# A change to a kernel

A Trainium2 kernel in raw Bass. Each change is traced through the code before it is run; then its result is given, and at the end why.

## The inputs

From the reference program:

~~~python
D_MODEL = 1024
BATCH = 1
SEQ = 512
DEPTH = 1
MEM_LEN = 256
HEAD_DIM = 64
ATTN_WIDTH = D_MODEL // 2
N_Q_HEADS = ATTN_WIDTH // HEAD_DIM
N_KV_HEADS = N_Q_HEADS // 4
Q_PER_KV = N_Q_HEADS // N_KV_HEADS
WINDOW = 128
BLOCK = 128
CONV_CH = D_MODEL // 4
CONV_WIDTH = 31
MEM_WIDTH = D_MODEL // 4
N_MEM_HEADS = MEM_WIDTH // HEAD_DIM
MIX_WIDTH = ATTN_WIDTH + CONV_CH + MEM_WIDTH
ROPE_THETA = 500000.0
ROPE_DIM = HEAD_DIM // 4
D_FF = 256 * math.ceil(8 * D_MODEL / 3 / 256)
EPS = 1e-6
Q_COLS = N_Q_HEADS * HEAD_DIM
KV_COLS = N_KV_HEADS * HEAD_DIM
GLU_COLS = 2 * CONV_CH
MQ_COLS = N_MEM_HEADS * HEAD_DIM
IN_COLS = Q_COLS + 2 * KV_COLS + GLU_COLS + MQ_COLS
SPLITS = [Q_COLS, Q_COLS + KV_COLS, Q_COLS + 2 * KV_COLS, Q_COLS + 2 * KV_COLS + GLU_COLS]
DEPTH_2 = 2
N_MIXERS = 2
N_HEADS = 16
N_KV_HEADS_2 = 4
GROUP = N_HEADS // N_KV_HEADS_2
IDX_HEADS = 8
IDX_DIM = 64
TOPK_MAX = 256
Q_BLOCK = 128
ROPE_THETA_2 = 10000.0
CONV_WIDTH_2 = 3
NORM_EPS = 1e-6
def setup_inputs(seed=0):
    out = dict(first_inputs(seed))
    for name, value in second_inputs(seed + 1).items():
        if name != "x":
            out[name + "_2"] = value
    return out
def setup_inputs(seed=0):
    import zlib
    import numpy as np
    out = dict(_drawn_inputs(seed))
    spreads = {}
    factors = {'g_q': 7.972,
     'g_k': 7.877,
     'sinks': 64.0,
     'b_dw': 3.859,
     'g_conv_ln': 2.918,
     'b_conv_ln': 8.0,
     'g_mem': 8.0,
     'g_mq': 8.0,
     'g_mk': 8.0,
     'norm1_g_2': 4.602,
     'norm2_g_2': 7.299,
     'attn_q_norm_g_2': 8.0,
     'attn_k_norm_g_2': 8.0,
     'idx_k_ln_g_2': 8.0,
     'idx_k_ln_b_2': 8.0}
    for name, (base, spread) in spreads.items():
        noise = np.random.default_rng([zlib.crc32(name.encode()), seed]).standard_normal(out[name].shape)
        drawn = base * np.exp(spread * noise) if base else spread * noise
        out[name] = __import__('jax').numpy.asarray(drawn.astype(out[name].dtype))
    for name, factor in factors.items():
        out[name] = (out[name] * factor).astype(out[name].dtype)
    return out
~~~

## The kernel

This version passes the check below. Parts that the changes do not touch are left out, as marked.

~~~python
import numpy as np
import concourse.bass as bass
from concourse import mybir
F32 = mybir.dt.float32
F32R = mybir.dt.float32r
BF16 = mybir.dt.bfloat16
I32 = mybir.dt.int32
ALU = mybir.AluOpType
ACT = mybir.ActivationFunctionType
AX = mybir.AxisListType
T = 512
NF = 22
NEG = -1.0e30
FLOOR = -3.0e38
KB = 1024
# ... lines 16 to 38 left out
    def matmul(self, out, lhsT, rhs, start, stop):
        n = _free(rhs)
        self.columns = n * lhsT.shape[0] / 128
        return (0.417 if lhsT.dtype == F32R else 1.67) * n + 2
    def transpose(self, out, in_, ident):
        self.columns = 128
        return 54.0
    def activation(self, out, in_, func, bias=0.0, scale=1.0, accum_out=None):
        t = 93 + 0.834 * _free(in_)
        for k in (bias, scale):
            if type(k) is not float:
                t += 93
        return t + (93 if accum_out is not None else 0)
    def tensor_tensor(self, out, in0, in1, op):
        if self.kind == "gp":
            if op == ALU.pow:
                return 630 + 160.0 * _free(in0)
            return 150 + 2.11 * _free(in0)
        return 69 + 1.042 * _free(in0)
    def scalar_tensor_tensor(self, out, in0, scalar, in1, op0, op1):
        return 69 + 1.042 * _free(in0) + (0 if type(scalar) is float else 61)
# ... lines 60 to 85 left out
        self.before = line.last.get(thread)
# ... lines 87 to 98 left out
        self.was, self.board.thread = self.board.thread, self.name
# ... lines 100 to 110 left out
class Line:
# ... lines 112 to 118 left out
    def wait(self, *marks):
        _flat(marks, self.held.setdefault(self.thread(), []))
# ... lines 121 to 128 left out
    def do(self, make, *marks):
        return self.add(make, marks, self.sem, 1)
    def go(self, make, *marks):
        self.add(make, marks, None, 0)
    def dma(self, slot, out, in_, *marks):
        return self.add(lambda e: e.dma_start(out, in_), marks, slot.sem, 16)
    def emit(self, engine):
        seen = {}
        for op in self.order:
# ... lines 138 to 143 left out
            if op.sem is not None:
# ... lines 145 to 155 left out
def arrange(board, slack=100.0):
# ... lines 157 to 185 left out
    while left:
# ... lines 187 to 219 left out
        if op.sem is not None:
# ... lines 221 to 235 left out
    def take(self):
        i = self.n % len(self.tiles)
        self.n += 1
        return i, self.tiles[i], list(self.freed[i])
    def give(self, i, *marks):
        self.freed[i] = list(marks)
def two_blocks(nc, d, out_t, stage=99, dbg=None):
# ... lines 243 to 245 left out
    dv = Line(board, nc.alloc_semaphore("dv"), "dv")
    ac = Line(board, nc.alloc_semaphore("ac"), "ac")
    gp = Line(board, nc.alloc_semaphore("gp"), "gp")
    sp = Line(board, nc.alloc_semaphore("sp"), "sp")
    on = lambda name: Thread(board, name)
    base = (nc.sbuf_base + 63) // 64 * 64
    top = [base]
    def keep(name, shape, dtype):
        n = 4
        for s in shape[1:]:
            n *= s
        at = top[0]
        top[0] += (n + 63) // 64 * 64
        return nc.alloc_sbuf_tensor_at("s_" + name, shape, dtype, offset=at)
    X = keep("x", [128, 8, T], F32)
    n_at = top[0]
    NH = keep("nh", [128, 8, T], F32R)
    NL = keep("nl", [128, 8, T], F32R)
    arena = top[0]
    HH = keep("hh", [128, NF, T], F32R)
    HL = keep("hl", [128, NF, T], F32R)
    NRAW, NSPLIT = 4, 3
    RAW = [keep(f"raw{i}", [128, 1024], F32) for i in range(NRAW)]
    WH = [keep(f"wh{i}", [128, 1024], F32R) for i in range(NSPLIT)]
    WL = [keep(f"wl{i}", [128, 1024], F32R) for i in range(NSPLIT)]
# ... lines 271 to 277 stand in the diff
    MOD = keep("mod", [128, 96], F32)
    ones = keep("ones", [128, 1], F32)
    half = keep("mhalf", [128, 64], F32)
# ... lines 281 to 285 left out
    SS = keep("ss", [128, 80], F32)
    RR = keep("rr", [128, 80], F32)
    small = keep("small", [128, 3, 40], F32)
    newt = keep("newt", [128, 32], F32)
# ... lines 290 to 295 left out
    assert top[0] <= 229344, top[0]
    print('left', 229344 - top[0])
    def vec(name, a=0, n=1):
        s = VEC[name][0] + a
        return V[:, s:s + n]
    ident = C[:, 0:128]
    def at(name, shape, dtype, offset):
        return nc.alloc_sbuf_tensor_at("s_" + name, shape, dtype, offset=offset)
    PS = nc.alloc_psum_tensor("ps", [128, 8, 512], F32)
    free = [[] for _ in range(8)]
    def slot(name):
        return Slot(nc.alloc_semaphore(name))
    m_v = sp.dma(slot("io_v"), V[:, :], d["vec"])
# ... lines 309 to 374 left out
    def split_to(number):
        while len(w_ready) <= number and st["prep"] < len(stream):
# ... lines 377 to 386 left out
            else:
# ... lines 388 to 390 left out
                m1 = ac.do(lambda e, raw=raw, s=s, n=n: e.activation(WH[s][:, 0:n], raw[:, 0:n], ACT.Copy),
                           raw_mark[i], was)
                m2 = lo_on["e"].do(lambda e, raw=raw, s=s, n=n: e.tensor_tensor(
                    WL[s][:, 0:n], raw[:, 0:n], f32r(WH[s][:, 0:n]), ALU.subtract), raw_mark[i], m1, was)
# ... lines 395 to 397 left out
    def take(ahead=NSPLIT - 1):
        w = st["used"]
        st["used"] += 1
        prep(w + ahead)
        marks, s = w_ready[w]
        return w, WH[s], WL[s], marks
    def mm3(out, a, b, start, stop, mark=False):
        ah, al = a
        bh, bl = b
# ... lines 407 to 412 stand in the diff
    m_ones = dv.do(lambda e: e.memset(ones[:, :], 1.0))
    m_half = dv.do(lambda e: e.memset(half[:, :], -0.5))
    m_onesq = dv.do(lambda e: e.memset(onesq[:, :], 1.0 / 256))
# ... lines 416 to 424 left out
    m_c_in = sp.dma(slot("cin"), CACT[:, :], d["c"].to_broadcast([128, 1024]))
    m_pos = sp.dma(slot("pos"), posi[:, :], d["pos"])
    class Norm:
# ... lines 428 to 431 left out
        def add(self, m, mark, src=None):
            src = X[:, m, :] if src is None else src
            if m == 0:
                self.acc = ac.do(lambda e: e.activation(ACC[:, :], src, ACT.Square), mark, *acc_free)
                return
            i, t, was = tt.take()
            sq = ac.do(lambda e: e.activation(t[:, :], src, ACT.Square), mark, was)
# ... lines 439 to 444 left out
        def early(self):
            pe.wait(self.acc, m_ones, free[6])
# ... lines 447 to 463 left out
    acc_free = []
    rc_free = []
    rb_free = []
    rb_reads = []
    def spread(mark):
        pe.wait(mark, m_c, free[7])
# ... lines 470 to 476 left out
        free[7] = [m2]
# ... lines 478 to 485 left out
    n_free = []
    h_free = [[]]
    def project(w, bank, xin, rhs_pair, nk=8, beside=None):
        i, wh, wl, marks = w
        pe.wait(marks, free[bank])
        for k in range(nk):
            pe.wait(xin[k])
# ... lines 493 to 500 left out
    def project2(banks, xin):
        units = [take(NSPLIT - 1), take(NSPLIT - 2)]
        for (i, wh, wl, marks), bank in zip(units, banks):
            pe.wait(marks, free[bank])
        for k in range(8):
            pe.wait(xin[k])
# ... lines 507 to 513 left out
    def ffn(xin, post, rmark_fn, tail, norm, beside={}):
        rmark = None
        hm = []
        was = h_free[0]
# ... lines 518 to 557 left out
        for m in range(8):
            bank = 4 + m % 2
            for a, b in ((0, 8), (8, 15), (15, 22)):
                i, wh, wl, marks = take()
                pe.wait(marks, free[bank])
                for k in range(a, b):
                    pe.wait(hm[k])
# ... lines 565 to 628 left out
    def rope(x, C, S, nf, mark, tables, q=None):
# ... lines 630 to 639 left out
        else:
            v1 = t1[:, 0:n].rearrange("p (h f) -> p h f", f=x.shape[2])
            v2 = t2[:, 0:n].rearrange("p (h f) -> p h f", f=x.shape[2])
            f = lambda t: t.unsqueeze(1).to_broadcast([128, x.shape[1], t.shape[1]])
        lo, hi = slice(0, nf), slice(nf, 2 * nf)
        a = (q or dv).do(lambda e: e.tensor_tensor(v1, x, f(C), ALU.mult), mark, tables, w1)
        b = dv.do(lambda e: e.tensor_tensor(v2[..., lo], x[..., hi], f(S[..., lo]), ALU.mult), mark, tables, w2)
        c = dv.do(lambda e: e.tensor_tensor(v2[..., hi], x[..., lo], f(S[..., hi]), ALU.mult), mark, tables, w2)
# ... lines 648 to 651 left out
    def rsqrt(y, x, t, *marks, between=lambda: None):
        yi, xi = y.bitcast(I32), x.bitcast(I32)
        a = dv.do(lambda e: e.tensor_scalar(yi, xi, 1, None, ALU.logical_shift_right), *marks)
        a = dv.do(lambda e: e.tensor_scalar(yi, yi, -1.0, float(0x5F3759DF), ALU.mult, ALU.add), a)
        for _ in range(3):
            between()
            a = dv.do(lambda e: e.tensor_tensor(t, y, y, ALU.mult), a)
            between()
            a = dv.do(lambda e: e.scalar_tensor_tensor(t, t, -0.5, x, ALU.mult, ALU.mult), a)
            between()
            a = dv.do(lambda e: e.scalar_tensor_tensor(y, t, 1.5, y, ALU.add, ALU.mult), a)
        return a
    def head_sums(x, ss, n, mark):
        squares, sums = [], []
        for a in range(0, n, 8):
# ... lines 667 to 670 left out
            s = dv.do(lambda e, a=a, k=k, t=t: e.tensor_reduce(
                ss[:, a:a + k], t[:, 0:k * 64].rearrange("p (h f) -> p h f", f=64), AX.X, ALU.add), sq)
            tt.give(i, s)
            squares.append(sq)
            sums.append(s)
        return squares, sums
    def head_inverse(ss, r, n, sums, between=lambda: None):
        m = dv.do(lambda e: e.tensor_scalar(ss[:, 0:n], ss[:, 0:n], 1.0 / 64, 1e-6, ALU.mult, ALU.add), sums)
        return rsqrt(r[:, 0:n], ss[:, 0:n], newt[:, 0:n], m, between=between)
    def head_rms(x, ss, r, n, mark, between=lambda: None):
        return head_inverse(ss, r, n, head_sums(x, ss, n, mark)[1], between)
# ... lines 682 to 689 stand in the diff
            b = dv.do(lambda e: e.tensor_tensor(lo, src, f32r(hi), ALU.subtract), a, was)
        else:
            a = ac.do(lambda e: e.activation(hi, src, ACT.Copy, scale=scale), mark, was)
            b = dv.do(lambda e: e.scalar_tensor_tensor(lo, src, scale, f32r(hi), ALU.mult, ALU.subtract), a, was)
        if bank is not None:
            free[bank] = [b]
        return [a, b]
# ... lines 697 to 710 left out
    def tables1():
        R = ROPE1
        m = angles(0, 8, C[:, 384:392], R[0], R[1])
        m_rope1.extend([m, with_gain(8, R[0], R[1], vec("gq_r", 0, 16), R[2], R[3], m),
                        with_gain(8, R[0], R[1], vec("gk_r", 0, 16), R[4], R[5], m)])
    def tables2():
        R = ROPE2
        m = angles(1, 32, C[:, 392:424], R[0], R[1])
        m_rope2.extend([m, with_gain(32, R[0], R[1], vec("gq2", 0, 64), R[2], R[3], m),
                        with_gain(32, R[0], R[1], vec("gk2", 0, 64), R[4], R[5], m)])
    ffn(list(xin), True, nn.finish, tail1(n2, "g_mix"), n2, {3: tables1, 6: tables2})
    norm = n2
    def finish():
# ... lines 724 to 726 left out
        sp.wait(ends)
# ... lines 728 to 746 left out
    def softmax_rows(P, heads, nk, read, bias, den, rd, marks, extra=None):
        pm = []
        for h in heads:
            pm.append(ac.do(lambda e, h=h: e.activation(P[:, h, nk], read(h)[0], ACT.Exp, bias=bias[:, h:h + 1],
                                                        accum_out=den[:, h:h + 1], **read(h)[1]), marks))
        return pm
    def normalise(P, heads, nk, rd, mark):
        return [gp.do(lambda e, h=h: e.tensor_scalar(P[:, h, nk], P[:, h, nk], rd[:, h:h + 1], 0.0,
# ... lines 755 to 773 left out
                products.pop(0)()
    kraw = at("kraw", [128, 4, 128], F32, arena + 48 * KB)
    qraw = at("qraw", [128, 4, 512], F32, arena + 40 * KB)
# ... lines 777 to 790 stand in the diff
    MVl = at("mvl", [128, 2, 256], F32R, arena + 38 * KB)
    PTh = [at(f"pth{i}", [128, 512], F32R, arena + (40 + 4 * i) * KB) for i in range(4)]
    PTl = [at(f"ptl{i}", [128, 512], F32R, arena + (42 + 4 * i) * KB) for i in range(4)]
    YH = at("yh", [128, 8, T], F32R, arena + 56 * KB)
    YL = at("yl", [128, 8, T], F32R, arena + 72 * KB)
    memh = at("memh", [128, 8, 256], F32R, arena + 56 * KB)
    meml = at("meml", [128, 8, 256], F32R, arena + 72 * KB)
    CACC = at("cacc", [128, 2, T], F32, arena + 64 * KB)
    CACC2 = at("cacc2", [128, T], F32, arena + 68 * KB)
    CTMP = at("ctmp", [128, T], F32, arena + 84 * KB + 512)
    HPAD = at("hpad", [128, 2, 544], F32, arena + 80 * KB)
    PP = [at(f"pp{i}", [128, 8, 256], F32, n_at + 8 * i * KB) for i in range(3)]
    lo_on["e"] = gp
    was = h_free[0]
    xin1 = list(xin)
    blk = lambda b: slice(b * 128, (b + 1) * 128)
# ... lines 807 to 816 left out
    def conv_steps():
        for j, c in taps:
            w = vec("w_dw", c * 31 + j)
# ... lines 820 to 852 left out
        free[gb] = [a]
# ... lines 854 to 857 left out
        free[ab] = [a]
# ... lines 859 to 867 left out
    def mem_steps():
        for m in range(8):
            g = vec("g_mem", m)
            src = memraw[:, m, :]
# ... lines 872 to 883 left out
    def token_major(groups, banks, xpair, xmarks, nblk, cols, per, beside=None, k=0):
        for u in range(groups):
            i, wh, wl, marks = take()
            pe.wait(marks)
            kk = min(per, 8 - k)
            for q in range(kk):
                pe.wait(xmarks[k])
                w = (wh[:, q * cols:(q + 1) * cols], wl[:, q * cols:(q + 1) * cols])
                for b in range(nblk):
                    if k == 0:
                        pe.wait(free[banks[b]])
# ... lines 895 to 916 left out
    with on("k"):
# ... lines 918 to 921 left out
        m_k = rope(k4, ROPE1[4][:, :, :], ROPE1[5][:, :, :], 8, a, m_rope1)
    m_rmem = []
    def mem_norm():
        pe.wait(macc, m_ones, free[6])
# ... lines 926 to 928 left out
        acc_free[:] = [m]
        a = dv.do(lambda e: e.tensor_scalar(SS[:, 64:66], PS[:, 6, 0:2], 1.0 / 1024, 1e-6, ALU.mult, ALU.add), m)
        free[6] = [a]
        m_rmem[:] = [gp.do(lambda e: e.tensor_tensor(RR[:, 64:66], SS[:, 64:66], half[:, 0:2], ALU.pow), a, m_half)]
    with on("mem"):
        mem_norm()
    with on("rmq"):
# ... lines 936 to 938 left out
    n_free[:] = [mq_]
    with on("q"):
        qm = []
        for b in range(4):
            a = ac.do(lambda e, b=b: e.activation(qraw[:, b, :], PS[:, b, :], ACT.Copy, scale=rc[:, b:b + 1]), mq_, was)
# ... lines 944 to 947 left out
    def memb(k, b):
        s = slice(b * 128, (b + 1) * 128)
        return memh[:, k, s], meml[:, k, s]
    with on("q"):
        sq, sums = head_sums(qraw[:, :, :].rearrange("p b n -> p (b n)"), SS[:, 0:32], 32, qm)
        m_q = rope(q4, ROPE1[2][:, :, :], ROPE1[3][:, :, :], 8, [qm, sq], m_rope1)
    token_major(2, (6, 7), memb, mem_m, 2, 512, 2)
    with on("rq"):
# ... lines 956 to 975 stand in the diff
    def mkv_out():
        for b in range(2):
            r = RR[:, 64 + b:65 + b]
            mkm.append(ac.do(lambda e, b=b, r=r: e.activation(mkraw[:, b, :], PS[:, 6 + b, 0:256], ACT.Copy, scale=r),
                             mm_, m_rmem, n_free))
            mvm.append(two_parts(MVh[:, b, :], MVl[:, b, :], PS[:, 6 + b, 256:512], mm_, was, scale=r, bank=6 + b))
    def mk_norm():
        m_rmk = head_rms(mkraw[:, :, :].rearrange("p b n -> p (b n)"), SS[:, 56:64], rmk, 8, mkm)
# ... lines 984 to 993 stand in the diff
    for i in range(3):
        pp.give(i, n_free)
    t_bank = Ring([4, 5])
    o_bank = Ring([6, 7])
    small_free = [[], [], []]
    sinks = vec("sinks", 0, 8)
# ... lines 1000 to 1005 stand in the diff
    s_bank = Ring([0, 1])
    def new_step():
        st_ = Step()
        st_.s, st_.pi, st_.was_p = pp.take()
        st_.P = PP[st_.pi]
        st_.o = st_.s % 3
        st_.small = lambda j, n: small[:, st_.o, 8 * j:8 * j + n]
        st_.ms = {}
        return st_
    def window(n):
        st_ = new_step()
        P = st_.P
        k0 = 0 if n == 0 else (n - 1) * 128
        c0 = 128 if n == 0 else 0
        nk = slice(c0, 256)
        mx, nm, den, rd, sk = (st_.small(j, 8) for j in range(5))
        st_.pm = [None, None]
        def soft(g):
            def f():
                hs = slice(4 * g, 4 * g + 4)
                tops = []
                for i in range(4):
                    e_ = 4 * g + i
                    m = dv.do(lambda e, i=i, e_=e_: e.tensor_tensor_reduce(
                        P[:, e_, nk], PS[:, 2 * g + i // 2, i % 2 * 256 + c0:i % 2 * 256 + 256], C[:, 128 + c0:384],
                        rq[:, n * 8 + 2 * i + g:n * 8 + 2 * i + g + 1], FLOOR, ALU.add, ALU.max, mx[:, e_:e_ + 1]),
                        st_.ms[2 * (i | 1) + g], m_rq8, m_c, st_.was_p, small_free[st_.o])
# ... lines 1033 to 1037 left out
                pm = softmax_rows(P, range(4 * g, 4 * g + 4), nk, lambda h: (P[:, h, nk], {}), nm, den, rd, b)
# ... lines 1039 to 1041 left out
                st_.pm[g] = normalise(P, range(4 * g, 4 * g + 4), nk, rd, c)
                small_free[st_.o] = [small_free[st_.o] if g else None, st_.pm[g][-1]]
            return f
        def score(i):
            def f():
                pe.wait(kT, qT[i])
                for g in range(2):
# ... lines 1049 to 1059 stand in the diff
                if first:
                    st_.ob = o_bank.take()[1]
                bank_t = t_bank.take()[1]
                m = transposes(bank_t, [(P[:, 4 * g + i, c * 128:(c + 1) * 128], i * 128) for i in range(4)], st_.pm[g])
                if g == 1 and last:
                    pp.give(st_.pi, m)
                    p_last.append(m)
                k, kk, pw = pt.take()
                parts = two_parts(PTh[kk][:, :], PTl[kk][:, :], PS[:, bank_t, :], m, pw, bank=bank_t)
                ob = st_.ob
                def product():
                    pe.wait(parts, vm)
                    if first:
                        pe.wait(free[ob])
                    kb = n - 1 + c
                    m = mm3(PS[:, ob, :], (Vh[:, kb, :], Vl[:, kb, :]), (PTh[kk][:, :], PTl[kk][:, :]),
                            first, last, mark=True)
                    pt.give(k, m)
                    if last:
                        rows = slice(64 * g, 64 * g + 64)
                        src = PS[rows, ob, :].rearrange("p (i t) -> p i t", i=4)
                        ym[n].append(two_parts(YH[rows, 0:4, blk(n)], YL[rows, 0:4, blk(n)], src, m, mem_used,
# ... lines 1082 to 1085 left out
        st_.scores = [score(i) for i in range(4)]
        st_.softs = [soft(0), soft(1)]
        st_.turns = [turn(g, c, c == chunks[0], c == chunks[-1]) for g in range(2) for c in chunks]
        return st_
    def memory_step(n):
        st_ = new_step()
# ... lines 1092 to 1094 left out
        nk = slice(0, 256)
        def rest():
# ... lines 1097 to 1099 left out
            a = dv.do(lambda e: e.tensor_reduce(mx, PS[:, b0:b0 + 2, :].rearrange("p a (h k) -> p (a h) k", k=256),
                                                AX.X, ALU.max), list(st_.ms.values()), small_free[st_.o])
            a = dv.do(lambda e: e.scalar_tensor_tensor(pair(nm), pair(mx), -1.0, rgp, ALU.mult, ALU.mult), a, m_rmq8)
            pm = []
            for h in range(4):
                j = h % 2 * 2 + h // 2
                pm.append(ac.do(lambda e, h=h, j=j: e.activation(
                    P[:, h, :], PS[:, b0 + j // 2, j % 2 * 256:j % 2 * 256 + 256], ACT.Exp, bias=nm[:, j:j + 1],
                    scale=r[:, h:h + 1], accum_out=den[:, h:h + 1]), a, st_.was_p))
                free[b0 + j // 2] = [pm[-1]]
            c = dv.do(lambda e: e.reciprocal(rd, den), pm)
            st_.pm = normalise(P, range(4), nk, rd, c)
            small_free[st_.o] = [st_.pm[-1]]
        def score(p):
# ... lines 1114 to 1128 stand in the diff
                if c == 0:
                    st_.ob = o_bank.take()[1]
                    st_.pts = []
                bank_t = t_bank.take()[1]
                m = transposes(bank_t, [(P[:, h, blk(c)], h * 128) for h in range(4)], st_.pm)
                if c == 1:
                    pp.give(st_.pi, m)
                    p_last.append(m)
                k, kk, pw = pt.take()
                parts = two_parts(PTh[kk][:, :], PTl[kk][:, :], PS[:, bank_t, :], m, pw, bank=bank_t)
# ... lines 1139 to 1142 left out
                def product():
                    pe.wait(mvm, free[ob])
                    for p in range(2):
                        for c in range(2):
                            k, kk, parts = pts[c]
                            pe.wait(parts)
                            m = mm3(PS[:, ob, p * 256:p * 256 + 256], (MVh[:, c, blk(p)], MVl[:, c, blk(p)]),
# ... lines 1150 to 1153 left out
                    for g in range(2):
                        rows = slice(64 * g, 64 * g + 64)
                        src = PS[rows, ob, :].rearrange("p (a t) -> p a t", a=2)[:, :, g * 128:g * 128 + 128]
                        ym[4 + n].append(two_parts(YH[rows, 6:8, blk(n)], YL[rows, 6:8, blk(n)], src, m,
# ... lines 1158 to 1160 left out
        st_.scores = [score(0), score(1)]
        st_.softs = [rest]
        st_.turns = [turn(0), turn(1)]
        return st_
    def conv_norm_mean():
        pe.wait(conv_m, m_onesq, free[2])
# ... lines 1167 to 1175 left out
        free[2] = [a]
        return sq
    def conv_norm_var(sq):
        pe.wait(free[2])
# ... lines 1180 to 1187 left out
        free[2] = [a]
        return gp.do(lambda e: e.tensor_tensor(rc[:, :], rv[:, :], half[:, 0:4], ALU.pow), a, rc_free)
    def conv_out(mark):
        pe.wait(mark, m_c, free[3])
# ... lines 1192 to 1204 left out
        free[3] = [a]
# ... lines 1206 to 1209 left out
    def go_through(st_, name):
# ... lines 1211 to 1213 left out
        for i, f in enumerate(st_.softs):
            with on(f"x{name}{i}"):
                f()
        for i, f in enumerate(st_.turns):
            g = i * len(st_.softs) // len(st_.turns)
            with on(f"t{name}{g}"):
                f()
            with on(f"p{name}{g}"):
# ... lines 1222 to 1224 left out
    with on("mq"):
# ... lines 1226 to 1231 left out
    with on("mk"):
# ... lines 1233 to 1237 left out
    conv_all.extend(conv_m)
    with on("cn"):
        sq = conv_norm_mean()
        mark = conv_norm_var(sq)
        conv_out(mark)
    for n in range(4):
        go_through(memory_step(n), f"m{n}")
# ... lines 1245 to 1250 stand in the diff
    ymarks.update({k: [ym[4 + n] for n in range(4)] for k in (6, 7)})
    ymarks.update({k: ym_conv for k in (4, 5)})
    def out_projection(A, B, marks, korder, tail, norm):
        for m_ in range(8):
            bank = 4 + m_ % 2
            i, wh, wl, wm = take()
            pe.wait(wm, free[bank])
            for n, k in enumerate(korder):
                if m_ == 7 and n == 7:
                    norm.early()
                pe.wait(marks[k])
                c = k * 128
                mk = mm3(PS[:, bank, :], (wh[:, c:c + 128], wl[:, c:c + 128]), (A[:, k, :], B[:, k, :]),
# ... lines 1264 to 1267 left out
    def tail_add(norm, gname):
        def tail(m, bank, mark):
# ... lines 1270 to 1273 left out
            xin[m] = times_g(m, gname, a, [n_free, p_last])
# ... lines 1275 to 1296 left out
    def modulated(norm, l, half_):
# ... lines 1298 to 1300 left out
        def low(m, i, t, n, h):
            lo = dv.do(lambda e: e.tensor_tensor(NL[:, m, :], t[:, :], f32r(NH[:, m, :]), ALU.subtract),
                       n, h, n_free)
            xin[m] = [h, lo]
            tt.give(i, h, lo)
        for m in range(8):
# ... lines 1307 to 1310 left out
            h = ac.do(lambda e, m=m, t=t, A=A, B=B: e.activation(NH[:, m, :], t[:, :], ACT.Identity,
                                                                 bias=B, scale=A), a, m_mod, n_free)
            n = gp.do(lambda e, t=t, A=A, B=B: e.tensor_scalar(t[:, :], t[:, :], A, B, ALU.mult, ALU.add), a, h, m_mod)
            x_read[m] = [x_read[m], a]
            if late is not None:
# ... lines 1316 to 1318 left out
        free[7] = [a]
    def tail2(norm, l, part, out=False):
        def tail(m, bank, mark):
# ... lines 1322 to 1325 left out
            if norm is not None:
                norm.add(m, a)
                x_read[m] = [norm.acc if m < 7 else norm.last[2]]
        return tail
# ... lines 1330 to 1339 stand in the diff
    MK = at("mk", [128, 1152], BF16, arena + 48 * KB + 4608)
    q2raw = at("q2raw", [128, 2, 4, 512], F32, arena + 56 * KB)
# ... lines 1342 to 1349 stand in the diff
    wiraw = at("wiraw", [128, 4, 8], F32, arena + 86 * KB)
    kih = at("kih", [128, T], F32R, cact_at)
    kil = at("kil", [128, T], F32R, cact_at + 2 * KB)
    OH, OL = NH, NL
    lo_on["e"] = gp
    was = h_free[0]
# ... lines 1356 to 1358 left out
    with on("kk"):
        for b in range(4):
            kim.append(ac.do(lambda e, b=b: e.activation(kiraw[:, b, 0:64], PS[:, 4 + b, 256:320], ACT.Copy),
                             m_kk, was))
            wim.append(ac.do(lambda e, b=b: e.activation(wiraw[:, b, :], PS[:, 4 + b, 320:328], ACT.Copy,
                                                         scale=float(8 ** -0.5 * 64 ** -0.5)), was))
            k2m.append(ac.do(lambda e, b=b: e.activation(k2raw[:, b, :], PS[:, 4 + b, 0:256], ACT.Copy), was))
            free[4 + b] = [k2m[-1]]
    m_qi = token_major(4, (0, 1, 2, 3), nxb, xin, 4, 512, 2)
    with on("ki"):
# ... lines 1369 to 1371 left out
        full4 = lambda v: v.unsqueeze(2).to_broadcast([128, 4, 64])
        over4 = lambda v: v.unsqueeze(1).to_broadcast([128, 4, 64])
# ... lines 1374 to 1377 left out
        c = dv.do(lambda e: e.tensor_tensor(ki, ki, full4(s4), ALU.subtract), a)
# ... lines 1379 to 1384 left out
        a = dv.do(lambda e: e.tensor_tensor(ki, ki, over4(vec("ig", 0, 64)), ALU.mult), a, m_v)
        a = dv.do(lambda e: e.tensor_tensor(ki, ki, over4(vec("ib", 0, 64)), ALU.add), a)
        a = rope(kiraw[:, :, 0:64].unsqueeze(2), R[0][:, :, :], R[1][:, :, :], 32, a, m_rope2)
        m_ki = dv.do(lambda e: e.tensor_copy(kiraw[:, :, 64:128], kiraw[:, :, 0:64]), a)
    with on("k2"):
        m_rk2 = head_rms(k2raw[:, :, :].rearrange("p b n -> p (b n)"), SS[:, 0:16], RR[:, 0:16], 16, k2m)
        k16 = k2raw[:, :, :].rearrange("p b (h f) -> p (b h) f", f=64)
        m_k2 = []
        for a_ in range(0, 16, 8):
            a = dv.do(lambda e, a_=a_: e.tensor_tensor(
                k16[:, a_:a_ + 8, :], k16[:, a_:a_ + 8, :],
                RR[:, a_:a_ + 8].unsqueeze(2).to_broadcast([128, 8, 64]), ALU.mult), m_rk2, k2m)
            b_ = a_ // 4
            v4 = k2raw[:, b_:b_ + 2, :].rearrange("p b (h f) -> p b h f", f=64)
            m_k2.append(rope(v4, R[4][:, b_:b_ + 2, :], R[5][:, b_:b_ + 2, :], 32, a, m_rope2))
    qim = []
    for b in range(4):
        with on(f"qi{b}"):
            a = ac.do(lambda e, b=b: e.activation(qiraw[:, b, :], PS[:, b, :], ACT.Copy), m_qi, was)
            free[b] = [a]
            qim.append(rope(qiraw[:, b, :].rearrange("p (h f) -> p h f", f=64), R[0][:, b, :], R[1][:, b, :], 32,
                            a, m_rope2, gp))
    with on("ki"):
# ... lines 1408 to 1427 stand in the diff
    mk_m = {}
    idx_done = []
    it = Ring([at(f"it{i}", [128, T], F32, arena + (40 + 2 * i) * KB) for i in range(4)])
    def index(b):
        nk = (b + 1) * 128
        o = off[b]
# ... lines 1434 to 1444 stand in the diff
                          ms, tw, was)
                free[bank] = [a]
                w = wiraw[:, b, h:h + 1]
                if h == 0:
                    m1 = dv.do(lambda e, t=t, w=w, o=o, nk=nk: e.tensor_scalar(
                        SC[:, o:o + nk - 128], t[:, 0:nk - 128], w, None, ALU.mult), a, wim, was)
                    m2 = dv.do(lambda e, t=t, w=w, o=o, nk=nk: e.scalar_tensor_tensor(
                        SC[:, o + nk - 128:o + nk], t[:, nk - 128:nk], w, C[:, 256:384], ALU.mult, ALU.add), a, m_c)
                    m = [m1, m2]
                else:
                    m = dv.do(lambda e, t=t, w=w, o=o, nk=nk: e.scalar_tensor_tensor(
                        SC[:, o:o + nk], t[:, 0:nk], w, SC[:, o:o + nk], ALU.mult, ALU.add), a, m)
                it.give(i, m)
        i_last.append(ms)
        idx_done.append(m)
        with on(f"top{b}"):
            row = SC[:, o:o + nk]
            e8 = SS[:, 8 * b:8 * b + 8]
            for _ in range(16):
                m = dv.do(lambda e: e.max(e8, row), m, m_k2)
                m = dv.do(lambda e: e.match_replace(row, e8, row, FLOOR), m)
            mk_m[b] = dv.do(lambda e: e.tensor_scalar(MK[:, o:o + nk], row, 0.5 * FLOOR, NEG, ALU.is_gt,
# ... lines 1467 to 1469 left out
    def queries(hf):
# ... lines 1471 to 1473 left out
        for b in range(4):
            with on(f"q{hf}{b}"):
                a = ac.do(lambda e, b=b, hf=hf, banks=banks: e.activation(q2raw[:, hf, b, :], PS[:, banks[b], :],
                                                                          ACT.Copy), mq2, was)
# ... lines 1478 to 1483 left out
        with on(f"q{hf}r"):
# ... lines 1485 to 1494 left out
    n_free[:] = [m_vv]
    v2m = []
# ... lines 1497 to 1502 stand in the diff
        with on(f"qT{c}"):
# ... lines 1504 to 1510 stand in the diff
        pt.give(i, q2_done[i // 2 * 4:i // 2 * 4 + 4])
    pp = Ring([0, 1])
    for i in range(2):
        pp.give(i, ki_done, k2_done, qi_done, idx_done)
# ... lines 1515 to 1528 stand in the diff
        p = g // 2
        s, pi, was_p = pp.take()
        P = P2[pi]
        o = s % 2
        mx, nm, den, rd = (small2[:, o, 4 * j:4 * j + 4] for j in range(4))
        mask = C[:, 256:384] if b == 0 else MK[:, off[b]:off[b] + nk]
        a = []
        for i in range(4):
            col = b * 8 + 2 * i + g % 2
            r = q2r[:, p, col:col + 1]
            m = dv.do(lambda e, i=i, r=r: e.tensor_tensor_reduce(
                P[:, i, 0:nk], PS[:, i, 0:nk], mask, r, FLOOR, ALU.add, ALU.max, mx[:, i:i + 1]),
                ms[i], m_rq2, mk_m.get(b), was_p, small_free[o])
# ... lines 1542 to 1544 left out
        pm = [ac.do(lambda e, i=i: e.activation(P[:, i, 0:nk], P[:, i, 0:nk], ACT.Exp, bias=nm[:, i:i + 1],
                                                accum_out=den[:, i:i + 1]), a) for i in range(4)]
        c = dv.do(lambda e: e.reciprocal(rd, den), pm)
        out = [gp.do(lambda e, i=i: e.tensor_scalar(P[:, i, 0:nk], P[:, i, 0:nk], rd[:, i:i + 1], 0.0,
# ... lines 1549 to 1552 left out
    def values2(b, g, st_):
# ... lines 1554 to 1557 left out
        for c in range(b + 1):
            with on(f"t{b}{g}"):
                tb, bank_t, _ = t_bank.take()
                m = transposes(bank_t, [(P[:, i, blk(c)], i * 128) for i in range(4)], pm)
# ... lines 1562 to 1564 left out
                parts = two_parts(PT2h[kk][:, :], PT2l[kk][:, :], PS[:, bank_t, :], m, pw, bank=bank_t)
            with on(f"p{b}{g}"):
                pe.wait(parts, v2m)
                if c == 0:
                    pe.wait(free[bank_o])
                m = mm3(PS[:, bank_o, :], (v2h[:, c, blk(p)], v2l[:, c, blk(p)]), (PT2h[kk][:, :], PT2l[kk][:, :]),
                        c == 0, c == b, mark=True)
                pt.give(k, m)
        with on(f"p{b}{g}"):
            rows = slice(64 * (g % 2), 64 * (g % 2) + 64)
            src = PS[rows, bank_o, :].rearrange("p (i t) -> p i t", i=4)
            om[b].append(two_parts(OH[rows, 4 * p:4 * p + 4, blk(b)], OL[rows, 4 * p:4 * p + 4, blk(b)], src, m, n_free,
                                   bank=bank_o))
    for b in range(4):
        for g in range(4):
            with on(f"s{b}{g}"):
                ms = scores2(b, g)
# ... lines 1582 to 1587 stand in the diff
    h_free[0] = [m]
    if stage <= 4:
        return finish()
# ... lines 1591 to 1597 left out
    ZH = at("zh", [128, 8, T], F32R, arena)
    ZL = at("zl", [128, 8, T], F32R, arena + 16 * KB)
    ZP = [at(f"zp{i}", [128, 514], F32, arena + (32 + 3 * i) * KB) for i in range(2)]
    was = h_free[0]
# ... lines 1602 to 1604 left out
    for c in range(8):
# ... lines 1606 to 1611 left out
        a = ac.do(lambda e, t=t: e.activation(t[:, :], PS[:, 0, :], ACT.Copy), mc, tw)
        free[0] = [a]
        Z = ZP[c % 2]
        a = dv.do(lambda e, t=t, Z=Z: e.tensor_tensor(Z[:, 2:514], PS[:, 1, :], t[:, :], ALU.mult), a, mu, zfree[c % 2], was)
        free[1] = [a]
        w = [vec("conv_w", c * 3 + j) for j in range(3)]
# ... lines 1618 to 1624 left out
        free[2] = [a]
# ... lines 1626 to 1639 left out
    K, N = w.shape
    return np.ascontiguousarray(w.reshape(K // 128, 128, N // 128, 128).transpose(2, 1, 0, 3)).reshape(N // 128, 128, K)
def _tout(w, per, np):
    K, N = w.shape
    return np.ascontiguousarray(w.reshape(8 // per, per, 128, N).transpose(0, 2, 1, 3)).reshape(8 // per, 128, per * N)
def layout(inputs, np):
# ... lines 1646 to 1686 left out
    rows = lambda v: np.broadcast_to(v.reshape(1, -1), (128, v.size))
    one = np.ones(16, np.float32)
# ... lines 1689 to 1739 left out
~~~

## The check

Each version is built for the chip and then run in the instruction-level simulator with its race detector on. The run must end, and the outputs must be finite and agree with the reference within bounds. A version can fail by a data race, a semaphore race, a deadlock, NaN or inf, wrong values, a read of memory that it has not written, or a refusal by the build. The simulator fills memory that was never written with NaN and refuses most reads of bytes that still belong to an earlier tile.

## Change 1, to the kernel above

~~~diff
--- before.py
+++ after.py
@@ -271,7 +271,9 @@
     V = keep("vec", [128, NVEC], F32)
     C = keep("cst", [128, NCST], F32)
     tt = Ring([keep(f"t{i}", [128, T], F32) for i in range(4)])
+    acc_at = top[0]
     ACC = keep("acc", [128, T], F32)
+    rb_at = top[0]
     RB = keep("rb", [128, T], F32)
     cact_at = top[0]
     CACT = keep("cact", [128, 1024], F32)
@@ -407,6 +409,12 @@
         pe.go(lambda e: e.matmul(out, ah, bh, start=start, stop=False))
         pe.go(lambda e: e.matmul(out, ah, bl, start=False, stop=False))
         f = lambda e: e.matmul(out, al, bh, start=False, stop=stop)
+        if mark:
+            return pe.do(f)
+        pe.go(f)
+    def mm2(out, s, b, mark=True):
+        pe.go(lambda e: e.matmul(out, s, b[0], start=True, stop=False))
+        f = lambda e: e.matmul(out, s, b[1], start=False, stop=True)
         if mark:
             return pe.do(f)
         pe.go(f)
@@ -682,8 +690,26 @@
     def transposes(bank, parts, *marks):
         pe.wait(list(marks), m_c, free[bank])
         for src, col in parts:
-            m = pe.do(lambda e, src=src, col=col: e.transpose(PS[0:src.shape[1], bank, col:col + 128], src, ident))
+            if src.shape[1] == 64:
+                src = src.unsqueeze(1).to_broadcast([128, 2, 64])
+            m = pe.do(lambda e, src=src, col=col: e.transpose(PS[:, bank, col:col + 128], src, ident))
         return m
+    ROWS = (slice(0, 64), slice(64, 128))
+    def stacked(S, bank, mark, was=None, scale=None):
+        out = []
+        for g in range(2):
+            r, o = ROWS[g], ROWS[1 - g]
+            k = 1.0 if scale is None else scale[r, :]
+            a = ac.do(lambda e, g=g, r=r, k=k: e.activation(S[g][r], PS[r, bank, :], ACT.Copy, scale=k), mark, was)
+            if scale is None:
+                b = dv.do(lambda e, g=g, r=r, o=o: e.tensor_tensor(S[g][o], PS[r, bank, :], f32r(S[g][r]),
+                                                                   ALU.subtract), a, was)
+            else:
+                b = dv.do(lambda e, g=g, r=r, o=o, k=k: e.scalar_tensor_tensor(
+                    S[g][o], PS[r, bank, :], k, f32r(S[g][r]), ALU.mult, ALU.subtract), a, was)
+            out += [a, b]
+        free[bank] = [b]
+        return out
     def two_parts(hi, lo, src, mark, was=None, scale=None, bank=None):
         if scale is None:
             a = ac.do(lambda e: e.activation(hi, src, ACT.Copy), mark, was)
@@ -777,14 +803,12 @@
     mqraw = at("mqraw", [128, 4, 256], F32, arena + 50 * KB)
     mkraw = at("mkraw", [128, 2, 256], F32, n_at + 24 * KB)
     memraw = at("memraw", [128, 8, 256], F32, arena)
-    qTh = at("qth", [128, 4, T], F32R, arena)
-    qTl = at("qtl", [128, 4, T], F32R, arena + 8 * KB)
-    kTh = at("kth", [128, T], F32R, arena + 16 * KB)
-    kTl = at("ktl", [128, T], F32R, arena + 18 * KB)
-    mqTh = at("mqth", [128, 2, T], F32R, arena + 20 * KB)
-    mqTl = at("mqtl", [128, 2, T], F32R, arena + 24 * KB)
-    mkTh = at("mkth", [128, 2, 256], F32R, arena + 28 * KB)
-    mkTl = at("mktl", [128, 2, 256], F32R, arena + 30 * KB)
+    qS = at("qs", [128, 8, T], F32R, arena)
+    kH = [at(f"kh{g}", [128, T], F32R, arena + (16 + 2 * g) * KB) for g in range(2)]
+    kL = [at("kl0", [128, T], F32R, rb_at), at("kl1", [128, T], F32R, n_at + 30 * KB)]
+    mqS = at("mqs", [128, 4, T], F32R, arena + 20 * KB)
+    mkH = at("mkh", [128, 4, 256], F32R, arena + 28 * KB)
+    mkL = at("mkl", [128, 4, 256], F32R, n_at + 26 * KB)
     Vh = at("vh", [128, 4, 128], F32R, arena + 32 * KB)
     Vl = at("vl", [128, 4, 128], F32R, arena + 34 * KB)
     MVh = at("mvh", [128, 2, 256], F32R, arena + 36 * KB)
@@ -956,20 +980,23 @@
         m_rq = head_inverse(SS[:, 0:32], rq, 32, sums)
         m_rq8 = dv.do(lambda e: e.tensor_scalar(rq, rq, 0.125, None, ALU.mult), m_rq)
     with on("k"):
-        m = transposes(4, [(kraw[:, b, :], b * 128) for b in range(4)], m_k)
+        kT = []
+        for g in range(2):
+            m = transposes(4 + g, [(kraw[:, b, 64 * g:64 * g + 64], b * 128) for b in range(4)], m_k)
+            kT.append(two_parts(kH[g][:, :], kL[g][:, :], PS[:, 4 + g, :], m, [was, rb_free, n_free],
+                                scale=vec("gk_n"), bank=4 + g))
         kT_turn = m
-        kT = two_parts(kTh[:, :], kTl[:, :], PS[:, 4, :], m, was, scale=vec("gk_n"), bank=4)
     qT = []
     qwas = [was, mem_m]
     with on("q"):
         for c in range(4):
             m = transposes(c, [(qraw[:, b, blk(c)], b * 128) for b in range(4)], m_q)
-            qT.append(two_parts(qTh[:, c, :], qTl[:, c, :], PS[:, c, :], m, qwas, scale=vec("gq_n"), bank=c))
+            qT.append(stacked([qS[:, 2 * c, :], qS[:, 2 * c + 1, :]], c, m, qwas, scale=vec("gq_n")))
     raw_done = [m]
     mqT, mkT = [], []
     def mq_turn(p):
         m = transposes(4 + p, [(mqraw[:, b, blk(p)], b * 128) for b in range(4)], mqm)
-        mqT.append(two_parts(mqTh[:, p, :], mqTl[:, p, :], PS[:, 4 + p, :], m, was, scale=vec("gmq"), bank=4 + p))
+        mqT.append(stacked([mqS[:, 2 * p, :], mqS[:, 2 * p + 1, :]], 4 + p, m, was, scale=vec("gmq")))
         raw_done.append(m)
     mkm, mvm = [], []
     m_mk = []
@@ -984,10 +1011,13 @@
         m_mk.append(dv.do(lambda e: e.tensor_tensor(mk8, mk8, rmk.unsqueeze(2).to_broadcast([128, 8, 64]),
                                                     ALU.mult), m_rmk))
     def mk_turn():
-        bank = t_bank.take()[1]
-        m = transposes(bank, [(mkraw[:, b, blk(p)], p * 256 + b * 128) for p in range(2) for b in range(2)], m_mk)
-        mkT.append(two_parts(mkTh[:, :, :], mkTl[:, :, :], PS[:, bank, :].rearrange("p (a n) -> p a n", a=2), m,
-                             was, scale=vec("gmk"), bank=bank))
+        for p in range(2):
+            bank = t_bank.take()[1]
+            m = transposes(bank, [(mkraw[:, b, p * 128 + g * 64:p * 128 + g * 64 + 64], g * 256 + b * 128)
+                                  for g in range(2) for b in range(2)], m_mk)
+            mkT.append(two_parts(mkH[:, 2 * p:2 * p + 2, :], mkL[:, 2 * p:2 * p + 2, :],
+                                 PS[:, bank, :].rearrange("p (a n) -> p a n", a=2), m,
+                                 [was, n_free], scale=vec("gmk"), bank=bank))
         p_last.append(m)
     pt = Ring([0, 1, 2, 3])
     pp = Ring([0, 1, 2])
@@ -1000,6 +1030,7 @@
     m_ns = dv.do(lambda e: e.tensor_scalar(nsink[:, :], sinks, -1.0, None, ALU.mult), m_v)
     class Step:
         pass
+    kl_last = [None, None, None]
     ym = [[] for _ in range(8)]
     p_last = []
     mem_used = []
@@ -1049,11 +1080,10 @@
                     bank = 2 * g + i // 2
                     if i % 2 == 0:
                         pe.wait(free[bank])
-                    rows = slice(64 * g, 64 * g + 64)
                     a = i % 2 * 256
-                    st_.ms[2 * i + g] = mm3(
-                        PS[:, bank, a + c0:a + 256], (qTh[rows, i, blk(n)], qTl[rows, i, blk(n)]),
-                        (kTh[rows, k0:(n + 1) * 128], kTl[rows, k0:(n + 1) * 128]), True, True, mark=True)
+                    st_.ms[2 * i + g] = mm2(PS[:, bank, a + c0:a + 256], qS[:, 2 * i + g, blk(n)],
+                                            (kH[g][:, k0:(n + 1) * 128], kL[g][:, k0:(n + 1) * 128]))
+                    kl_last[g] = st_.ms[2 * i + g]
             return f
         def turn(g, c, first, last):
             def f():
@@ -1114,15 +1144,14 @@
             def f():
                 if p == 0:
                     st_.b0 = 2 * (s_bank.take()[1])
-                pe.wait(mqT[p], mkT[0])
+                pe.wait(mqT[p], mkT[p])
                 for g in range(2):
                     bank = st_.b0 + g
                     if p == 0:
                         pe.wait(free[bank])
-                    rows = slice(64 * g, 64 * g + 64)
-                    st_.ms[2 * p + g] = mm3(
-                        PS[:, bank, p * 256:p * 256 + 256], (mqTh[rows, p, blk(n)], mqTl[rows, p, blk(n)]),
-                        (mkTh[rows, p, :], mkTl[rows, p, :]), True, True, mark=True)
+                    st_.ms[2 * p + g] = mm2(PS[:, bank, p * 256:p * 256 + 256], mqS[:, 2 * p + g, blk(n)],
+                                            (mkH[:, 2 * p + g, :], mkL[:, 2 * p + g, :]))
+                    kl_last[2] = st_.ms[2 * p + g]
             return f
         def turn(c):
             def f():
@@ -1245,6 +1274,8 @@
     if dbg:
         ends = [sp.dma(slot("dbg"), dbg["yh"], f32r(YH[:, :, :]), ym, ym_conv)]
         sp.wait(ends)
+    rb_free[:] = [kl_last[0]]
+    p_last.extend(kl_last[1:])
     norm = Norm()
     korder = (0, 1, 2, 3, 6, 7, 4, 5)
     ymarks = {k: [ym[n] for n in range(4)] for k in range(4)}
@@ -1330,10 +1361,9 @@
     if stage <= 3:
         return finish()
     modulated(norm, 0, 0)
-    q2h = at("q2h", [128, 8, T], F32R, arena)
-    q2l = at("q2l", [128, 8, T], F32R, arena + 16 * KB)
-    k2h = at("k2h", [128, 2, T], F32R, arena + 32 * KB)
-    k2l = at("k2l", [128, 2, T], F32R, arena + 36 * KB)
+    q2S = at("q2s_", [128, 16, T], F32R, arena)
+    k2H = [at(f"k2h{g}", [128, T], F32R, arena + (32 + 2 * g) * KB) for g in range(4)]
+    k2L = [at(f"k2l{g}", [128, T], F32R, o) for g, o in enumerate((cact_at, cact_at + 2 * KB, rb_at, acc_at))]
     v2h = at("v2h", [128, 4, 256], F32R, arena + 40 * KB)
     v2l = at("v2l", [128, 4, 256], F32R, arena + 44 * KB)
     SC = at("sc", [128, 1152], F32, arena + 48 * KB)
@@ -1342,8 +1372,7 @@
     PT2h = [at(f"pt2h{i}", [128, 512], F32R, arena + (56 + 4 * i) * KB) for i in range(4)]
     PT2l = [at(f"pt2l{i}", [128, 512], F32R, arena + (58 + 4 * i) * KB) for i in range(4)]
     P2 = [at(f"pp2{i}", [128, 4, 512], F32, arena + (72 + 8 * i) * KB) for i in range(2)]
-    qih = at("qih", [128, 4, T], F32R, arena)
-    qil = at("qil", [128, 4, T], F32R, arena + 8 * KB)
+    qiS = at("qis", [128, 8, T], F32R, arena)
     qiraw = at("qiraw", [128, 4, 512], F32, arena + 72 * KB)
     k2raw = at("k2raw", [128, 4, 256], F32, arena + 80 * KB)
     kiraw = at("kiraw", [128, 4, 128], F32, arena + 84 * KB)
@@ -1408,20 +1437,13 @@
         m = transposes(0, [(kiraw[:, b, :], b * 128) for b in range(4)], m_ki)
         kiT = two_parts(kih[:, :], kil[:, :], PS[:, 0, :], m, mod_marks, bank=0)
         ki_done = m
-    kT2 = []
-    with on("k2"):
-        for p in range(2):
-            bank = 1 + p
-            m = transposes(bank, [(k2raw[:, b, blk(p)], b * 128) for b in range(4)], m_k2)
-            kT2.append(two_parts(k2h[:, p, :], k2l[:, p, :], PS[:, bank, :], m, was, bank=bank))
-        k2_done = m
     qiT = []
     qi_done = []
     for c in range(4):
         with on(f"qiT{c}"):
             bank = (3, 0, 1, 2)[c]
             m = transposes(bank, [(qiraw[:, b, blk(c)], b * 128) for b in range(4)], qim)
-            qiT.append(two_parts(qih[:, c, :], qil[:, c, :], PS[:, bank, :], m, was, bank=bank))
+            qiT.append(stacked([qiS[:, 2 * c, :], qiS[:, 2 * c + 1, :]], bank, m, was))
             qi_done.append(m)
     off = {1: 0, 2: 256, 3: 640}
     i_last = []
@@ -1434,11 +1456,9 @@
         for h in range(8):
             g = h % 2
             bank = g * 2 + h // 2 % 2
-            rows = slice(64 * g, 64 * g + 64)
             with on(f"is{b}"):
                 pe.wait(qiT[h // 2], kiT, free[bank])
-                ms = mm3(PS[:, bank, 0:nk], (qih[rows, h // 2, blk(b)], qil[rows, h // 2, blk(b)]),
-                         (kih[rows, 0:nk], kil[rows, 0:nk]), True, True, mark=True)
+                ms = mm2(PS[:, bank, 0:nk], qiS[:, h, blk(b)], (kih[:, 0:nk], kil[:, 0:nk]))
             with on(f"iv{b}"):
                 i, t, tw = it.take()
                 a = ac.do(lambda e, t=t, bank=bank, nk=nk: e.activation(t[:, 0:nk], PS[:, bank, 0:nk], ACT.Relu),
@@ -1497,6 +1517,13 @@
     for b in range(4):
         with on(f"v{b}"):
             v2m.append(two_parts(v2h[:, b, :], v2l[:, b, :], PS[:, b, 0:256], m_vv, [was, idx_done], bank=b))
+    kT2 = []
+    with on("k2"):
+        for g in range(4):
+            m = transposes(4 + g, [(k2raw[:, b, 64 * g:64 * g + 64], b * 128) for b in range(4)], m_k2)
+            kT2.append(two_parts(k2H[g][:, :], k2L[g][:, :], PS[:, 4 + g, :], m, [was, i_last, rb_free, acc_free],
+                                 bank=4 + g))
+        k2_done = m
     qT2 = []
     q2_done = []
     for c in range(8):
@@ -1504,7 +1531,7 @@
             bank = 4 + c % 4
             m = transposes(bank, [(q2raw[:, c // 4, b, blk(c % 4)], b * 128) for b in range(4)],
                            q2m[4 * (c // 4):4 * (c // 4) + 4])
-            qT2.append(two_parts(q2h[:, c, :], q2l[:, c, :], PS[:, bank, :], m, [was, i_last], bank=bank))
+            qT2.append(stacked([q2S[:, 2 * c, :], q2S[:, 2 * c + 1, :]], bank, m, [was, i_last]))
             q2_done.append(m)
     pt = Ring([0, 1, 2, 3])
     for i in range(4):
@@ -1515,14 +1542,13 @@
     small_free = [[], []]
     def scores2(b, g):
         nk = (b + 1) * 128
-        rows = slice(64 * (g % 2), 64 * (g % 2) + 64)
         p = g // 2
         ms = []
-        pe.wait(kT2[p])
+        pe.wait(kT2[g])
         for i in range(4):
             pe.wait(qT2[4 * p + i], free[i])
-            ms.append(mm3(PS[:, i, 0:nk], (q2h[rows, 4 * p + i, blk(b)], q2l[rows, 4 * p + i, blk(b)]),
-                          (k2h[rows, p, 0:nk], k2l[rows, p, 0:nk]), True, True, mark=True))
+            ms.append(mm2(PS[:, i, 0:nk], q2S[:, 8 * p + 2 * i + g % 2, blk(b)],
+                          (k2H[g][:, 0:nk], k2L[g][:, 0:nk])))
         return ms
     def softmax2(b, g, ms):
         nk = (b + 1) * 128
@@ -1582,6 +1608,8 @@
             with on(f"x{b}{g}"):
                 cur = softmax2(b, g, ms)
             values2(b, g, cur)
+    rb_free[:] = ms
+    acc_free[:] = ms
     norm = Norm()
     m = out_projection(OH, OL, {k: [om[b] for b in range(4)] for k in range(8)}, tuple(range(8)), tail2(norm, 0, 2), norm)
     n_free[:] = [m]
~~~

### Trace

1. The diff, hunk by hunk.
 - `acc_at` and `rb_at` record offsets; no bytes are added.
 - `mm2` issues two matmuls in place of three.
 - `transposes` doubles a 64-column source with a broadcast; `stacked` is new.
 - Mixer 1 layout: `qS`, `kH`, `kL`, `mqS`, `mkH`, `mkL`. `kL[0]` lies on RB; `kL[1]` and `mkL` lie in the NH/NL area.
 - Key turns use banks 4 and 5; query turns use `stacked`; `mk_turn` takes `t_bank` twice.
 - `kl_last` is new; window and memory scores use `mm2`; `rb_free` and `p_last` are updated.
 - Mixer 2: `q2S`, `k2H`, `k2L`, `qiS`. The `k2` turn moves behind the index and V work, to banks 4 to 7. `rb_free` and `acc_free` are set to `ms` at the end.

2. Arithmetic of `mm2`. For g=0, `S[0]` holds hi in rows 0-63 and lo in rows 64-127; for g=1 these are swapped. The product with `b[0]` over 128 rows is hi·kh + lo·kh only if both halves of `b[0]` hold the same key. The second matmul adds hi·kl + lo·kl. The sum has all the old terms plus lo·lo. Do both halves hold the same key? The source `kraw[:, b, 64g:64g+64]`, repeated twice, gives 128 stationary columns, so output partitions j and 64+j get the same column. The index keys are already doubled by `tensor_copy(kiraw[:, :, 64:128], kiraw[:, :, 0:64])`. The algebra closes.

3. Gains. `two_parts` scales with a [128,1] `vec("gk_n")`. The old code applied that column to two heads in rows 0-63 and 64-127, and the new g=0 tile needs head 0's gain in the upper half. The old single g_k per head dimension serves both heads, so the column must be periodic; `gmk` likewise. `stacked` uses `scale[r, :]` with PSUM rows r, so each query head keeps its own rows.

4. Indices. Window i=3, g=1 reads `qS[:, 7]`, written by c=3 as `qS[:, 2*c+1]`. Memory p=1, g=0 reads `mqS[:, 2]` and `mkH[:, 2]`; `mk_turn` p=1 writes slots 2:4 from columns 128+64g, with g*256 as the slot column. Index h=5 reads `qiS[:, 5]`, which is c=2, g=1, as the old rows and `h // 2` did. Mixer 2, g=3, i=2 gives 8+4+1=13, that is c=6, upper half; `k2H[3]` comes from columns 192:256, the old p=1 upper rows. All match.

5. Legality in `stacked`. The Vector op reads `PS[r]` and `S[g][r]` and writes `S[g][o]`. Its one PSUM input, one SBUF input and pointer scalar start at r, so the SBUF starts agree. The output starts at 0 or 64, another quadrant; the Trainium skill's held model covers an output whose quadrant changes and only delays the instruction. The broadcast transpose source has dim 0 as partitions, then [0,2],[1,64]; a later dim is an element step, and step 0 on a read is expressible. Whether the builder's `transpose` checks the rank of its source cannot be seen; the element count is 128 and the output is [128,128].

6. PSUM inside `stacked`. Can a1 on Scalar overlap b0 on Vector in one bank? a1 reads rows 64-127 and b0 rows 0-63: different quadrants, which the Trainium skill's PSUM page says may be accessed together. a0 and b0 are ordered by `a`, a1 and b1 too. `free[bank] = [b]` names b1 only. b0 precedes b1 in the same thread on Vector, whose queue is strict FIFO, and b0 waited on a0. All four reads are covered.

7. Accumulation bits. In the window, bank 2g+i//2 gets i even in columns 0-255 and i odd in 256-511. The second group's start clears bits over the bank, but the first group's two matmuls were already issued. Data stays. Memory banks fill with p=0 then p=1 in the same way.

8. Bytes of mixer 1. `qS` 8·2 KB: arena 0-16. `kH` 16-20, `mqS` 20-28, `mkH` 28-32, `Vh` from 32. In the n area PP takes 0-24, `mkraw` 24-26, `mkL` 26-30, `kL[1]` 30-32. No overlap. `qS` over `memraw` waits `qwas`, which holds `mem_m`.

9. The n area. `kL[1]` and `mkL` wait `n_free`, set by `n_free[:] = [mq_]` before both sites. Is the later overwrite by `times_g` ordered after the reads? `kl_last[1]` and `kl_last[2]` are last in build order, though the arranger may move threads. Yet `p_last` gets a mark from every window's g=1 last transposes, which follow that step's softmax, which waits its scores; each memory step's c=1 turn does likewise. The overwrite is ordered for every step.

10. RB. `kL[0]` waits `rb_free`. Is every earlier reader of RB in that list at this point? The lines that fill `rb_free` and `rb_reads` are left out, as are the conv gate lines. Does `conv_out` write RB while `kL[0]` lives? It waits `free[3]` and ends `free[3] = [a]`; its body is left out too. `spread` uses bank 7, so `conv_out` is not shown calling it. The printed lines show no writer of RB in this span. The next RB write belongs to the norm after the out projection, whose matmuls wait all `ym`, so it follows every window score.

11. Banks and waits in mixer 1. The second key transpose uses bank 5 and waits `free[5]`; `mq_turn(1)` then waits the new free mark. `kT_turn = m` is the g=1 transpose, the later read of `kraw`, so it covers both. Two `t_bank` takes in `mk_turn` each go through `transposes`, which waits the bank. `mkT` now has two entries and `score` waits `mkT[p]`.

12. Mixer 2 bytes. `q2S` is 16·2 KB: arena 0-32; `k2H` 32-40; `v2h` at 40. `qiS` 0-16 is overwritten by `q2S` with `i_last`. `k2L[0]` and `k2L[1]` replace `kih` and `kil`, whose last matmuls for b=1,2,3 are in `i_last`. `k2L[2]` waits `rb_free`, `k2L[3]` waits `acc_free`, last set beside the ACC read by PE.

13. The moved `k2` turn. `k2raw` occupies 80-84 KB. P2 covers 72-88 KB, but `pp.give(i, ki_done, k2_done, ...)` runs after the new `k2_done`, so its first writes wait. PT2 at 56-72 KB does not touch it. `kT2` is defined before `scores2` runs. Banks 4-7 go through `free`, and the marks point only to ops built earlier, so no cycle forms.

14. End of mixer 2. ACC is rewritten by `norm.add(0)`, after the m=0 projection, which waits every `om[b]`; each came from scores of all g. `rb_free[:] = ms` and `acc_free[:] = ms` add the last g=3 marks.

15. Weighing. No printed line shows a fault. The riskiest new access is `kL[0]` on RB: its write is guarded by `[was, rb_free, n_free]`, and its reads end before the out projection completes. What remains is whether hidden RB users respect this (a race first, else wrong values), and a smaller risk of a builder refusal on the broadcast transpose. The forecast is a pass.

Verdict before the run: it passes the check (chance of passing: 76 in 100).

### Result

The version was refused by the build.

~~~text
AssertionError: matmul: the stationary operand (lhsT) lowers to [[512, 128], [0, 2], [1, 64]], which must be a [K, M] pattern with exactly one free dimension (got 3 dims including the partition dim); slice or rearrange lhsT so its free dims merge (the compiler back end: "RHS AP can only have one free dimension")
  line 759, in finish: @block.tensor
  line 761, in _: pe.emit(e)
  line 143, in emit: i = op.make(engine)
  line 695, in <lambda>: m = pe.do(lambda e, src=src, col=col: e.transpose(PS[:, bank, col:col + 128], src, ident))
~~~

## Trying a fix

The message refuses the stationary operand of `e.transpose`. `[512, 128]` is its partition dimension, a row of 512 elements, which fits `kraw` (4·128) and `mkraw` (2·256) alike. `[0, 2], [1, 64]` comes from the change's `src.unsqueeze(1).to_broadcast([128, 2, 64])`: a zero step and a unit step never merge, yet one free dimension is required. Step 5 left this rank open. The `k2raw` sources pass through the same helper.

A repair inside `transposes`, its callers unchanged, must place the same 64 transposed columns in PSUM partitions 0-63 and 64-127. Two plain transposes do so, each with a [128,64] source. Mending `transposes` cures every caller and needs no SBUF copy or further wait.

~~~diff
--- before.py
+++ after.py
@@ -691,7 +691,8 @@
         pe.wait(list(marks), m_c, free[bank])
         for src, col in parts:
-            if src.shape[1] == 64:
-                src = src.unsqueeze(1).to_broadcast([128, 2, 64])
-            m = pe.do(lambda e, src=src, col=col: e.transpose(PS[:, bank, col:col + 128], src, ident))
+            w = src.shape[1]
+            for r in range(0, 128, w):
+                m = pe.do(lambda e, src=src, col=col, r=r, w=w: e.transpose(
+                    PS[r:r + w, bank, col:col + 128], src, ident))
         return m
     ROWS = (slice(0, 64), slice(64, 128))
~~~

Each 64-column source now has one free dimension and is written at output partitions 0 and 64, both legal column tiles. The halves lie in different quadrants, so neither clears the other's bits, and the returned last mark covers both in queue order. New risks are the builder's handling of an output that starts at partition 64 and the doubled transpose count. The refusal may also have hidden a race on RB or ACC, whose users are partly left out. A pass remains likelier. Chance of passing: 70 in 100.

The patched version was refused by the build.

~~~text
DOES NOT COMPILE: (Matmult: I-3540)Source Kernel "kernel:"File "kernel.py",line 695 [INTERNAL_ERROR] [NCC_IBIR151] PSUM partition on transpose matrix multiplication outputs must be 0, got partition 64 instead!
[cut]
~~~

### A second try, on top of the first

The first fault, the two free dimensions of `lhsT`, is no longer reported; the patch for it fell short. It wrote the second copy with `e.transpose` at `PS[r:r + w, ...]` for `r` = 64, and error NCC_IBIR151 demands partition 0 for transpose outputs: "got partition 64 instead". Line 695 is that call, and the message is cut.

Inside `transposes`, its callers unchanged, the repair can give one [128,128] source with one free dimension and an output from partition 0. Doubling the 64 columns in SBUF supplies it. Each call has four blocks whose `col` values are 0, 128, 256 and 384, so one `tt` tile of 512 columns holds them. The copies wait for the source and the tile's last use, the transposes for the copies, and the tile is freed by the last transpose.

~~~diff
--- before.py
+++ after.py
@@ -689,10 +689,17 @@
         return head_inverse(ss, r, n, head_sums(x, ss, n, mark)[1], between)
     def transposes(bank, parts, *marks):
+        if parts[0][0].shape[1] == 64:
+            i, t, tw = tt.take()
+            copies = []
+            for src, col in parts:
+                for c0 in (col, col + 64):
+                    copies.append(dv.do(lambda e, src=src, c0=c0, t=t: e.tensor_copy(t[:, c0:c0 + 64], src),
+                                        list(marks), tw))
+            m = transposes(bank, [(t[:, col:col + 128], col) for _, col in parts], copies)
+            tt.give(i, m)
+            return m
         pe.wait(list(marks), m_c, free[bank])
         for src, col in parts:
-            w = src.shape[1]
-            for r in range(0, 128, w):
-                m = pe.do(lambda e, src=src, col=col, r=r, w=w: e.transpose(
-                    PS[r:r + w, bank, col:col + 128], src, ident))
+            m = pe.do(lambda e, src=src, col=col: e.transpose(PS[:, bank, col:col + 128], src, ident))
         return m
     ROWS = (slice(0, 64), slice(64, 128))
~~~

Every transpose is again a full [128,128] one into partitions 0-127, the form the passing kernel ran. No bytes are added. The returned mark follows the copies, so `kT_turn`, `p_last` and `k2_done` still cover the reads of the raw keys. Eight more takes shift the `tt` ring, which is harmless unless left-out code holds a tile across such a call. Hidden users of RB or ACC, or another build rule met by `stacked`, are the larger risks. Chance of passing: 72 in 100.

The patched version passed the check.

The pass confirms that one free dimension and an output from partition 0 satisfy the build; the patched version was not run on a chip. It cures the fault and keeps the `mm2` layout, at the cost of eight Vector copies per key call and a `tt` tile held until the last transpose. That no left-out line holds a `tt` tile across such a call rests on this pass, since those lines are not printed. The first try's "Two plain transposes do so" and "both legal column tiles" are false for a transpose, because an output at partition 64 is refused. The repair that passed does need an SBUF copy, which the first try denied.

## Why change 1 failed

One rule refused change 1, and a second refused the first try at mending it. The builder requires of a stationary operand a [K, M] pattern with exactly one free dimension, and the source of `e.transpose` is that operand. The compiler back end then requires a transpose's output to start at PSUM partition 0, so the second half cannot be written by a transpose of its own. Before the change the printed callers passed plain 128-column blocks and the output began at partition 0, so both rules held.

On a chip. The build refuses this version, so no program exists and nothing reaches a chip.

The trace in hindsight. Step 5 went wrong. It derived the right pattern, "dim 0 as partitions, then [0,2],[1,64]", and then accepted it because a later dimension is an element step and "step 0 on a read is expressible". That is the general rule for engine operands. What was not asked is which operand of the matmul this source becomes. In `e.transpose(PS[:, bank, col:col + 128], src, ident)` the output has as many partitions as the source has columns, and the earlier line wrote `PS[0:src.shape[1], bank, ...]`. The data therefore sits as `lhsT`, and the TensorE page of the Trainium skill gives the same form, `out = in.T @ identity`.

The step left the question of rank open, and step 15 then counted it as a small risk. It deserved to be the leading one, since that operand form was new in the change and every build reaches it. Step 15's "No printed line shows a fault" is false, because the printed line that broadcasts `src` is the fault. Step 2 relied on the same operand; its algebra stands in the patched version, where the copies supply the doubled columns.

To carry over. When a change feeds a transpose or a matmul's stationary side with a broadcast or rearranged view, write out its [step, count] list and check that the free dimensions merge into one. If they do not, one cure is to write the view out in SBUF, here the doubled columns, and to feed that copy instead. Keep the transpose's output starting at PSUM partition 0.
